# A change to a kernel

A Trainium2 kernel in Tile for eight cores. Each change is traced through the code before it is run; then its result is given, and at the end why.

## The inputs

From the reference program:

~~~python
D_MODEL = 2048
BATCH = 1
SEQ = 128
DEPTH = 1
DEC_BATCH = 1
DEC_SEQ = 256
PAST_LEN = 128
GRID_W = 64
HEAD_DIM = 128
W_A = D_MODEL // 4
W_B = D_MODEL // 4
W_C = D_MODEL // 4
W_D = D_MODEL // 4
N_HEADS_A = W_A // HEAD_DIM
N_HEADS_B = W_B // HEAD_DIM
N_GROUPS_D = 4
GROUP_D = W_D // N_GROUPS_D
POOL_WINDOWS = (2, 4, 8, 16)
CHUNK_A = 64
CHUNK_B = 128
CONV_W = 3
D_FF = 5632
EPS = 1e-6
SPLIT_SIZES = (W_A,) * 5 + (W_B,) * 2 + (W_C,) * 3 + (W_D,)
D_IN = sum(SPLIT_SIZES)
SPLIT_POINTS = [int(v) for v in np.cumsum(SPLIT_SIZES)[:-1]]
kernel_name = 'hymba_style_diffusion_hgrn2_sgu_conv_pool_step'
_first_inputs = setup_float32
_narrow_inputs = setup_float32
~~~

The reference program's inputs, by name, type and shape, before any split over the cores:

~~~text
x_prompt: bfloat16 [1, 128, 2048]
x_sample: bfloat16 [1, 256, 2048]
c: bfloat16 [1, 2048]
state_hgrn: bfloat16 [1, 1, 2, 4, 128, 128]
c_ctx: bfloat16 [2048]
w_ada: bfloat16 [1, 2048, 12288]
b_ada: bfloat16 [1, 12288]
norm_mix: bfloat16 [1, 2048]
norm_ffn: bfloat16 [1, 2048]
w_in: bfloat16 [1, 2048, 5632]
lb_logits: bfloat16 [1, 2, 512]
hgrn_norm: bfloat16 [1, 512]
sgu_norm: bfloat16 [1, 512]
w_sgu: bfloat16 [1, 4, 128, 128]
b_sgu: bfloat16 [1, 4, 128]
w_conv_c: bfloat16 [1, 3, 512]
w_pool: bfloat16 [1, 4, 128, 128]
pool_scale: bfloat16 [1, 512]
w_out: bfloat16 [1, 2048, 2048]
w_up: bfloat16 [1, 2048, 11264]
w_conv_ffn: bfloat16 [1, 3, 11264]
w_down: bfloat16 [1, 5632, 2048]
norm_final: bfloat16 [2048]
~~~

## The kernel

This version passes the check below. Parts that the changes do not touch are left out, as marked.

~~~python
import numpy as np
import ml_dtypes
import concourse.bass as bass
import concourse.tile as tile
from concourse import libnrt
from concourse import mybir
BF = mybir.dt.bfloat16
F32 = mybir.dt.float32
U8 = mybir.dt.uint8
AF = mybir.ActivationFunctionType
OP = mybir.AluOpType
AX = mybir.AxisListType
EPS = 1e-6
GROUPS = [list(range(8))]
def input_shard_spec():
    return {}
def _pos_table():
    q = 512
    freq = np.exp(-np.log(10000.0) * np.arange(q, dtype=np.float32) / q).astype(np.float32)
    r = np.arange(4, dtype=np.float32)[:, None] * freq[None]
    c = np.arange(64, dtype=np.float32)[:, None] * freq[None]
    ra = np.concatenate([np.sin(r), np.cos(r)], -1)
    ca = np.concatenate([np.sin(c), np.cos(c)], -1)
    ta = ra.T.reshape(8, 128, 4).transpose(1, 0, 2).reshape(128, 32)
    tb = ca.T.reshape(8, 128, 64).transpose(1, 0, 2).reshape(128, 512)
    return np.concatenate([ta, tb], 1).astype(ml_dtypes.bfloat16)
def _band(T, w):
    m = np.zeros((T, T), np.float32)
    for t in range(T):
        lo, hi = max(t - w // 2, 0), min(t + w // 2, T)
        m[t, lo:hi] = 1.0 / (hi - lo)
        m[t, t] -= 1.0
    return m.T
def _band_table():
    out = np.zeros((4, 128, 640), np.float32)
    for g, w in enumerate((2, 4, 8, 16)):
        out[g, :, :128] = _band(128, w)
        b = _band(256, w)
        out[g, :, 128:384] = b[:128]
        out[g, :, 384:640] = b[128:]
    return out.reshape(512, 640).astype(ml_dtypes.bfloat16)
LEVELS = (1, 2, 4, 8, 16, 32, 64)
def _mask_table():
    i = np.arange(128)
    out = np.zeros((128, 7, 128), np.uint8)
    for n, m in enumerate(LEVELS):
        same = (i[:, None] // (2 * m)) == (i[None, :] // (2 * m))
        other = (i[:, None] // m) != (i[None, :] // m)
        out[:, n, :] = (same & other)
    return out.reshape(128, 7 * 128)
def view(t, off, dims):
    a = t[:]
    return bass.AP(a.tensor, a.offset + off, [list(a.ap[0])] + [list(d) for d in dims])
def kernel(tc, ins, outs):
    nc = tc.nc
    V, S, G, T = nc.vector, nc.scalar, nc.gpsimd, nc.tensor
# ... lines 57 to 59 left out
    identd = nc.inline_tensor(np.eye(128, dtype=np.float32).astype(ml_dtypes.bfloat16), name="ident_tab")
    wq = []
    hold = []
    def wload(out, in_, eng=None):
        i = (eng or nc.sync).dma_start(out, in_)
        if hold:
            tc.add_manual_dep(i.ins, hold.pop().ins.name,
                              mybir.DependencyInfo(mybir.DependencyClass.Sync, mybir.DependencyReason.DATA),
                              reason="hold")
        if len(wq) >= 3:
            tc.add_manual_dep(i.ins, wq[-3].ins.name,
                              mybir.DependencyInfo(mybir.DependencyClass.Sync, mybir.DependencyReason.DATA),
                              reason="pace")
        wq.append(i)
        return i
    import contextlib
    es = contextlib.ExitStack()
    with es:
        pers = es.enter_context(tc.tile_pool(name="pers", bufs=1))
        psb = es.enter_context(tc.tile_pool(name="psb", bufs=5, space=bass.MemoryType.PSUM))
        pst = es.enter_context(tc.tile_pool(name="pst", bufs=3, space=bass.MemoryType.PSUM))
        def big():
            return psb.tile([128, 512], F32, name="big")
        def sml():
            return pst.tile([128, 512], F32, name="sml")
        def bigb():
            return psb.tile([128, 1024], BF, name="bigb", tag="big")
        def smlb():
            return pst.tile([128, 1024], BF, name="smlb", tag="sml")
        ET = mybir.EngineType
        man = tc.manual_schedule(engines={ET.PE, ET.DVE, ET.Activation, ET.SP, ET.Pool})
        man.__enter__()
        warm = pers.tile([128, 512], BF, name="warm")
        V.memset(warm[:], 0.0)
        epst = pers.tile([128, 1], F32, name="epst")
        V.memset(epst[:], EPS)
        scr = pers.tile([128, 2], F32, name="scr")
        V.memset(scr[:], 0.0)
        ident = pers.tile([128, 128], BF, name="ident")
        nc.sync.dma_start(ident[:], identd[:])
        vp = pers.tile([32, 128], BF, name="vp")
        vb = pers.tile([8, 256], BF, name="vb")
        vw = pers.tile([3, 2, 704], BF, name="vw")
        vwc = pers.tile([3, 2, 64], BF, name="vwc")
        vh = pers.tile([6, 128], BF, name="vh")
        def table(fn):
            S.activation(scr[:, 1:2], scr[:, 0:1], fn)
        early_cm = tc.tile_pool(name="early", bufs=1)
        early = early_cm.__enter__()
        xna = early.tile([128, 3, 2048], BF, name="xna", tag="xh")
# ... lines 110 to 115 left out
        post = early.tile([128, 544], BF, name="post")
# ... lines 117 to 123 left out
        kap = hd % 2
        oth = 1 - kap
        pair = pid // 4
        def heat(n):
            ps = big()
            for _ in range(n):
                T.matmul(ps[:], warm[:, 0:128], warm[:])
        heat(7)
        e1 = early.tile([128, 8, 8], F32, name="e1")
        cc1 = tc.collective(replica_groups=GROUPS, shared_outs=[e1[:]], sems=1)
        cc = cc1.__enter__()
        ones = pers.tile([128, 128], BF, name="ones")
        G.memset(ones[:], 1.0)
        ones32 = pers.tile([128, 128], F32, name="ones32")
        G.memset(ones32[:], 1.0)
        mhalf = pers.tile([128, 3], F32, name="mhalf")
# ... lines 140 to 144 left out
        wa1 = early.tile([128, 16, 2, 256], BF, name="wa1", tag="wa1")
# ... lines 146 to 148 left out
        win = early.tile([128, 16, 3, 256], BF, name="win")
# ... lines 150 to 163 left out
        def rsqrt3(ssq, n, name, pool, dt=F32):
            t = pool.tile([128, 3], F32, name=name + "_t")
            V.tensor_scalar(t[:], ssq, 1.0 / n, EPS, OP.mult, OP.add)
            r = pool.tile([128, 3], dt, name=name + "_r")
            G.tensor_tensor(r[:], t[:], mhalf[:], OP.pow)
            return r
        def rsqrt3a(ssq, n, name, pool, dt=F32):
            t = pool.tile([128, 3], F32, name=name + "_t")
            S.activation(t[:], ssq, AF.Sqrt, bias=epst[:], scale=1.0 / n)
            r = pool.tile([128, 3], dt, name=name + "_r")
            with nc.allow_low_precision(reason="row factor enters a bf16 matmul"):
                V.reciprocal(r[:], t[:])
            return r
        xT = early.tile([128, 16, 384], BF, name="xT", tag="xTm")
        posx = early.tile([128, 2, 8, 2, 64], BF, name="posx", tag="posx")
        for c in range(2):
            V.tensor_copy(posx[:, c], view(post, c * 2, [[4, 8], [1, 2], [0, 64]]))
        id32 = pers.tile([128, 128], F32, name="id32")
# ... lines 182 to 200 left out
        def squares(c):
            for k in range(16):
                sl = xT[:, k, c * 128:(c + 1) * 128]
                T.matmul(gram[:, c * 128:(c + 1) * 128], sl, sl, start=(k == 0), stop=(k == 15))
# ... lines 205 to 213 left out
        vpT = pers.tile([128, 48], F32, name="vpT")
        V.tensor_copy(vpT[:], vps[:, 0:48])
        vbT = vpT[:, 32:48].rearrange("p (j m) -> p m j", j=2)
        cvT = pers.tile([128, 32], BF, name="cvT")
        S.activation(cvT[:], vpT[:, 0:32], AF.Silu)
        table(AF.Sqrt)
        cvk = cvT[:].rearrange("p (v k) -> p k v", v=2)
        squares(0)
        gd = early.tile([128, 3, 128], F32, name="gd", tag="gd")
        V.tensor_tensor(gd[:], gram[:, 0:384].rearrange("p (c t) -> p c t", c=3),
                        id32[:].unsqueeze(1).to_broadcast([128, 3, 128]), OP.mult)
        ssq1 = early.tile([128, 3], F32, name="ssq1")
        V.reduce_sum(ssq1[:], gd[:], axis=AX.X)
        r1 = rsqrt3a(ssq1[:], 2048.0, "r1", early, BF)
        mp = sml()
        def gemv1(m, g):
            for k in range(g * 4, g * 4 + 4):
                for j in range(2):
                    mj = m * 2 + j
                    T.matmul(mp[:, mj * 2:mj * 2 + 2], wa1[:, k, m, j * 128:(j + 1) * 128], cvk[:, k, :],
                             start=(m == 1 and k == 0 and j == 0), stop=(m == 0 and k == 15 and j == 1))
        for g in range(4):
            gemv1(1, g)
# ... lines 237 to 240 left out
            T.matmul(rps[:, c * 128:(c + 1) * 128], r1[:, c:c + 1].to_broadcast([128, 128]), ident[:])
        for g in range(2, 4):
            gemv1(0, g)
        heat(12)
        rb1 = early.tile([128, 384], BF, name="rb1")
        S.copy(rb1[:], rps[:, 0:384])
        hT = early.tile([128, 16, 384], BF, name="hT", tag="xh")
        def norm_h(g, E=V):
            E.tensor_tensor(hT[:, g * 4:(g + 1) * 4, :], xT[:, g * 4:(g + 1) * 4, :],
                            rb1[:].unsqueeze(1).to_broadcast([128, 4, 384]), OP.mult)
        norm_h(0)
        pay1 = early.tile([128, 2, 2, 2], F32, name="pay1")
        V.tensor_tensor(pay1[:], mp[:, 0:8].rearrange("p (m j v) -> p m j v", m=2, v=2),
                        vbT[:, 0:2, :].unsqueeze(3).to_broadcast([128, 2, 2, 2]), OP.add)
        ipay = V.scalar_tensor_tensor(pay1[:, 1], pay1[:, 1], 1.0,
                                      vbT[:, 6, :].unsqueeze(2).to_broadcast([128, 2, 2]), OP.add, OP.mult)
        norm_h(1)
        norm_h(2)
        cc.remote_dma_broadcast_einops(e1[:], pay1[:].rearrange("p m j v -> p (m j v)"), remote_sem=cc.sems[0],
                                       repeat="R p f -> S p R f")
        norm_h(3, G)
        cc.wait_inc(cc.sems[0], 16, acquire=[e1[:]])
        cc1.__exit__(None, None, None)
        xown = pers.tile([128, 2, 384], BF, name="xown")
        G.tensor_copy(xown[:], xT[:, bass.ds(pid * 2, 2), :])
        Z0 = early.tile([128, 2, 384], F32, name="Z0")
        Z1 = early.tile([128, 2, 384], BF, name="Z1")
        Z2 = early.tile([128, 2, 384], BF, name="Z2")
        zs0 = early.tile([128, 384], F32, name="zs0")
        zs1 = early.tile([128, 384], BF, name="zs1")
        zs2 = early.tile([128, 384], BF, name="zs2")
        mine = early.tile([128, 2, 384], BF, name="mine")
        md_s = early.tile([128, 384], BF, name="md_s")
        e2 = early.tile([128, 8, 4], F32, name="e2")
        mo = early.tile([128, 2, 8, 384], BF, name="mo", tag="wa1")
        ccm = tc.collective(replica_groups=GROUPS, sems=7,
                            shared_outs=[Z0[:], Z1[:], Z2[:], mine[:], e2[:], mo[:, 0], mo[:, 1]])
        cx = ccm.__enter__()
        def send(dst, src, sem, flip, roles=(0, 1)):
            for arm in tc.SwitchCoreId([ET.Pool], n=128):
                r = arm.logical % 8
                if r % 2 not in roles:
                    continue
                phys = libnrt.logical_to_physical_core_id(arm.logical - r + (r ^ flip), arm.node_id_4)
                peer = libnrt.PhysicalAddress.from_phys(phys, node_id=arm.node_id_4)
                cx.remote_dma(dst((r >> 1) & 1), src, remote_sem=cx.sems[sem], pid=peer.pnc, routing_id=peer.rid,
                              dma_engine_mask=libnrt.get_dma_mask_from_physical(int(arm) % 128, phys))
# ... lines 288 to 293 left out
        maskt = early.tile([128, 7, 128], U8, name="maskt")
        gq(maskt[:], maskd[:].rearrange("p (l s) -> p l s", l=7))
        wsgu = early.tile([128, 128], BF, name="wsgu")
        gq(wsgu[:], ins["w_sgu"][0].rearrange("g c o -> (g c) o")[bass.ds(hd * 128, 128), :])
        s0 = early.tile([128, 2, 128], BF, name="s0")
        wpool = early.tile([128, 128], BF, name="wpool")
        bsg = early.tile([128, 128], BF, name="bsg")
        band = early.tile([128, 640], BF, name="band")
        nfb = pers.tile([128, 256], BF, name="nfb")
        def more_operands():
            gq(wpool[:], ins["w_pool"][0].rearrange("g c o -> (g c) o")[bass.ds(hd * 128, 128), :])
            gq(band[:], bandd[bass.ds(hd * 128, 128), :])
            gq(s0[:], ins["state_hgrn"][0, 0].rearrange("d h k v -> (h k) d v")[bass.ds(hd * 128, 128), :, :])
            gq(bsg[:], ins["b_sgu"][0, bass.ds(hd, 1), :].to_broadcast([128, 128]))
            gq(nfb[:], ins["norm_final"][bass.ds(pid * 256, 256)].unsqueeze(0).to_broadcast([128, 256]))
        wout = pers.tile([128, 16, 256], BF, name="wout")
# ... lines 310 to 312 left out
        wa2 = early.tile([128, 16, 3, 256], BF, name="wa2")
        wa3 = pers.tile([128, 16, 256], BF, name="wa3")
# ... lines 315 to 320 left out
        for first, n in ((0, 2), (2, 2)):
            for m in (1, 0):
                wt = pers.tile([128, 16, n * 128], BF, name=f"wup{m}_{first}")
                wupt[first, m] = wt
                for q in range(n):
                    wup[m * 5 + first + q] = (wt, q)
        def load_up(first, n, ms=(1, 0)):
            for m in ms:
                wt = wupt[first, m]
                for g in range(4):
                    wload(wt[:, g * 4:(g + 1) * 4, :],
                          wupv[:, g * 4:(g + 1) * 4, bass.ds(pid * 704 + m * 5632 + first * 128, n * 128)])
        KB = early.tile([128, 8, 2, 384], BF, name="KB", tag="xTm")
        QB = early.tile([128, 2, 384], BF, name="QB", tag="posx")
        k0 = early.tile([128, 384], BF, name="k0")
        q0 = early.tile([128, 384], BF, name="q0")
        Fm = [early.tile([128, 2, 384 // m], F32, name=f"F{m}") for m in LEVELS + (128,)]
        vg = early.tile([128, 384], BF, name="vg")
        pc = early.tile([128, 387], F32, name="pc")
        G.memset(pc[:], 0.0)
        st = early.tile([128, 4], F32, name="st")
        G.memset(st[:], 0.0)
        stout = pers.tile([128, 2, 128], BF, name="stout")
        G.memset(stout[:], 0.0)
        def blk(s, k, z, half):
            T.matmul(z[:, 0:384], win[:, k, s, bass.ds(half * 128, 128)], hT[:, k, :], start=(k == 0), stop=(k == 15))
        zP, zO = big(), big()
        for k in range(16):
            R, j = k // 2, k % 2
            for v, (lo, hi) in enumerate(((0, 128), (128, 384))):
                sc, sh = e1[:, R, 4 + j * 2 + v:5 + j * 2 + v], e1[:, R, j * 2 + v:1 + j * 2 + v]
                if k % 3 == 0 and k < 15:
                    S.activation(hT[:, k, lo:hi], hT[:, k, lo:hi], AF.Identity, bias=sh, scale=sc)
                else:
                    V.tensor_scalar(hT[:, k, lo:hi], hT[:, k, lo:hi], sc, sh, OP.mult, OP.add)
        for k in range(16):
            blk(0, k, zP, oth)
            if k % 2:
                blk(0, k // 2, zO, kap)
        V.tensor_copy(zs0[:], zP[:, 0:384])
        send(lambda q: Z0[:, q], zs0[:], 0, 2)
        cx.wait_inc(cx.sems[0], 16, acquire=[Z0[:]])
        more_operands()
        for k in range(8, 16):
            blk(0, k, zO, kap)
        def sel(t, off, m):
            return view(t, off, [[2 * m, 384 // (2 * m)], [384 + m, 2], [1, m]])
        def unsel(t, off, m):
            return view(t, off + m, [[2 * m, 384 // (2 * m)], [384 - m, 2], [1, m]])
        def kstep(E, n):
            m = LEVELS[n]
            E.tensor_tensor(sel(KB, (n + 1) * 768, m), sel(KB, n * 768, m),
                            view(Fm[n], 1, [[2, 192 // m], [384 // m - 1, 2], [0, m]]), OP.mult)
            E.tensor_copy(unsel(KB, (n + 1) * 768, m), unsel(KB, n * 768, m))
        def fstep(n):
            f4 = Fm[n][:].rearrange("p d (b h) -> p d b h", h=2)
            V.tensor_tensor(Fm[n + 1][:], f4[:, :, :, 0], f4[:, :, :, 1], OP.mult)
        z1 = big()
        with tc.If(role == 0) as cmp:
            table(AF.Sigmoid)
            own, rcv = bass.ds(kap, 1), bass.ds(oth, 1)
            zo1 = zO[:, 0:384].unsqueeze(1)
            S.activation(Fm[0][:, own, :], zo1, AF.Sigmoid)
            S.activation(Fm[0][:, rcv, :], Z0[:, rcv, :], AF.Sigmoid)
            S.activation(KB[:, 0, own, :], zo1, AF.Sigmoid, scale=-1.0)
            S.activation(KB[:, 0, rcv, :], Z0[:, rcv, :], AF.Sigmoid, scale=-1.0)
            zq = z1
            for k in range(16):
                blk(1, k, zq, kap)
            fstep(0)
            fstep(1)
            kstep(V, 0)
            kstep(V, 1)
            kstep(G, 2)
        with cmp.Else():
            table(AF.Gelu_apprx_tanh)
            S.copy(Z0[:, bass.ds(kap, 1), :], zO[:, 0:384].unsqueeze(1))
            S.activation(vg[:], Z0[:, 0, :], AF.Gelu_apprx_tanh)
            uP = z1
            for k in range(16):
                blk(1, k, uP, oth)
            vsq = early.tile([128, 384], BF, name="vsq")
            V.tensor_tensor(vsq[:], vg[:], vg[:], OP.mult)
            sp = sml()
            for c in range(3):
                T.matmul(sp[:, c:c + 1], vsq[:, c * 128:(c + 1) * 128], ones[:, 0:1])
            V.tensor_copy(st[:, 0:3], sp[:, 0:3])
            S.copy(zs1[:], uP[:, 0:384])
            send(lambda q: Z1[:, q], zs1[:], 1, 2)
        cx.remote_dma_broadcast_einops(e2[:], st[:], remote_sem=cx.sems[4], repeat="R p f -> S p R f")
        cx.wait_inc(cx.sems[4], 16, acquire=[e2[:]])
        vqT = pers.tile([128, 56], F32, name="vqT")
        def columns():
            vqs = smlb()
            for i in range(10):
                T.transpose(vqs[:, 4 * i:4 * i + 3], vw[:, i // 5, (i % 5) * 128:(i % 5 + 1) * 128], ident[0:3, 0:3])
            T.transpose(vqs[:, 40:43], vwc[:].rearrange("t m c -> t (m c)"), ident[0:3, 0:3])
            T.transpose(vqs[:, 48:54], vh[:, :], ident[0:6, 0:6])
            V.tensor_copy(vqT[:, 0:44].rearrange("p (i t) -> p i t", t=4)[:, :, 0:3],
                          vqs[:, 0:44].rearrange("p (i t) -> p i t", t=4)[:, :, 0:3])
            V.tensor_copy(vqT[:, 48:54], vqs[:, 48:54])
        with tc.If(role == 0) as cmp:
            table(AF.Sigmoid)
            V.tensor_tensor(QB[:, 1, :], zq[:, 0:384], Fm[0][:, 0, :], OP.mult)
            V.tensor_tensor(QB[:, 0, :], zq[:, 0:384], Fm[0][:, 1, :], OP.mult)
            S.copy(q0[:], zq[:, 0:384])
            V.tensor_tensor(k0[:], KB[:, 0, 0, :], KB[:, 0, 1, :], OP.add)
            for n in range(2, 7):
                fstep(n)
            kstep(G, 3)
            kstep(G, 4)
            AT = early.tile([128, 3, 128], BF, name="AT")
            Vn = early.tile([128, 3, 128], BF, name="Vn")
            sgm = early.tile([128, 384], F32, name="sgm")
            gsg = early.tile([128, 384], F32, name="gsg")
            yP, yO = big(), big()
            todo = [(k, yP, oth) for k in range(16)] + [(k, yO, kap) for k in range(16)]
            def fill(cnt):
                for _ in range(cnt):
                    if not todo:
                        return
                    k, z, half = todo.pop(0)
                    blk(2, k, z, half)
                    if k == 15 and half is oth:
                        S.copy(zs2[:], z[:, 0:384])
                        send(lambda q: Z2[:, q], zs2[:], 2, 2)
                        cx.wait_inc(cx.sems[2], 16, acquire=[Z2[:]])
                        for n in range(5, 7):
                            kstep(G, n)
                    elif k == 15:
                        S.copy(Z2[:, bass.ds(kap, 1), :], z[:, 0:384].unsqueeze(1))
                        S.activation(sgm[:], Z2[:, 1, :], AF.Sigmoid)
            def merge(n, sp):
                m = LEVELS[n]
                s3 = sp[:, 0:384].rearrange("p (c t) -> p c t", c=3)
                if m <= 16:
                    V.copy_predicated(AT[:], maskt[:, n, :].unsqueeze(1).to_broadcast([128, 3, 128]), s3)
                else:
                    for b in range(0, 128, 2 * m):
                        S.copy(AT[b:b + m, :, b + m:b + 2 * m], s3[b:b + m, :, b + m:b + 2 * m])
                        S.copy(AT[b + m:b + 2 * m, :, b:b + m], s3[b + m:b + 2 * m, :, b:b + m])
            fill(5)
            last = None
            for n, m in enumerate(LEVELS):
                nb = 128 // (2 * m)
                sp = sml()
                for c in range(3):
                    for h in (1, 0):
                        T.matmul(view(sp, c * 128 + h * m, [[2 * m, nb], [1, m]]), KB[:, n, 1 - h, c * 128:(c + 1) * 128],
                                 view(QB, h * 384 + c * 128 + h * m, [[2 * m, nb], [1, m]]))
                V.tensor_tensor(sel(QB, 0, m), sel(QB, 0, m),
                                view(Fm[n], 384 // m + 1, [[2, 192 // m], [-384 // m - 1, 2], [0, m]]), OP.mult)
                if n == 0:
                    sd = sml()
                    for c in range(3):
                        T.matmul(sd[:, c * 128:(c + 1) * 128], k0[:, c * 128:(c + 1) * 128], q0[:, c * 128:(c + 1) * 128])
                    V.tensor_tensor(AT[:], sd[:, 0:384].rearrange("p (c t) -> p c t", c=3),
                                    ident[:].unsqueeze(1).to_broadcast([128, 3, 128]), OP.mult)
                    columns()
                if last is not None:
                    merge(*last)
                last = (n, sp)
                fill(5)
            merge(*last)
            vps2 = smlb()
            for c in range(3):
                T.transpose(vps2[:, c * 128:(c + 1) * 128], Z2[:, 0, c * 128:(c + 1) * 128], ident[:])
            S.copy(Vn[:], vps2[:, 0:384].rearrange("p (c t) -> p c t", c=3))
            table(AF.Sqrt)
            qf2 = early.tile([128, 128], BF, name="qf2")
            qb2 = early.tile([128, 128], BF, name="qb2")
            V.tensor_scalar(qf2[:], QB[:, 1, 256:384], Fm[7][:, 0, 1:2], None, OP.mult)
            V.tensor_scalar(qb2[:], QB[:, 0, 128:256], Fm[7][:, 1, 2:3], None, OP.mult)
            sx = sml()
            T.matmul(sx[:, 0:128], KB[:, 7, 0, 128:256], QB[:, 1, 256:384])
            T.matmul(sx[:, 128:256], KB[:, 7, 1, 256:384], QB[:, 0, 128:256])
            ATx = early.tile([128, 2, 128], BF, name="ATx")
            V.tensor_copy(ATx[:], sx[:, 0:256].rearrange("p (c t) -> p c t", c=2))
            O = big()
            T.matmul(O[:, 128:256], s0[:, 0, :], QB[:, 1, 128:256], start=True, stop=False)
            T.matmul(O[:, 128:256], s0[:, 1, :], qb2[:], start=False, stop=False)
            T.matmul(O[:, 128:256], Vn[:, 2, :], ATx[:, 1, :], start=False, stop=False)
            T.matmul(O[:, 128:256], Vn[:, 1, :], AT[:, 1, :], start=False, stop=True)
            T.matmul(O[:, 256:384], s0[:, 0, :], qf2[:], start=True, stop=False)
            T.matmul(O[:, 256:384], s0[:, 1, :], QB[:, 0, 256:384], start=False, stop=False)
            T.matmul(O[:, 256:384], Vn[:, 1, :], ATx[:, 0, :], start=False, stop=False)
            T.matmul(O[:, 256:384], Vn[:, 2, :], AT[:, 2, :], start=False, stop=True)
            T.matmul(O[:, 0:128], Vn[:, 0, :], AT[:, 0, :])
            osq = early.tile([128, 384], BF, name="osq")
            S.activation(osq[:], O[:, 0:384], AF.Square)
            V.scalar_tensor_tensor(gsg[:], Z2[:, 1, :], vqT[:, 48:49], sgm[:], OP.mult, OP.mult)
            so3 = sml()
            for c in range(3):
                T.matmul(so3[:, c:c + 1], osq[:, c * 128:(c + 1) * 128], ones[:, 0:1])
            ks = smlb()
            T.transpose(ks[:, 0:128], KB[:, 7, 0, 0:128], ident[:])
            T.transpose(ks[:, 128:256], KB[:, 7, 1, 0:128], ident[:])
            on = early.tile([128, 384], F32, name="on", tag="gd")
            V.tensor_tensor(on[:], O[:, 0:384], gsg[:], OP.mult)
            ro = rsqrt3a(so3[:, 0:3], 128.0, "ro", early, BF)
            rop = sml()
            for c in range(3):
                T.matmul(rop[:, c * 128:(c + 1) * 128], ro[:, c:c + 1].to_broadcast([128, 128]), ident[:])
            V.tensor_tensor(mine[:, 1, :], on[:], rop[:, 0:384], OP.mult)
            kN = early.tile([128, 2, 128], BF, name="kN")
            S.copy(kN[:], ks[:, 0:256].rearrange("p (c t) -> p c t", c=2))
            sps = sml()
            T.matmul(sps[:, 0:128], kN[:, 0, :], Vn[:, 0, :])
            T.matmul(sps[:, 128:256], kN[:, 1, :], Vn[:, 0, :])
            S.copy(stout[:], sps[:, 0:256].rearrange("p (c t) -> p c t", c=2))
            cx.wait_inc(cx.sems[3], 16, acquire=[mine[:, 0]])
        with cmp.Else():
            table(AF.Gelu_apprx_tanh)
            cx.wait_inc(cx.sems[1], 16, acquire=[Z1[:]])
            uO = big()
            for k in range(16):
                blk(1, k, uO, kap)
            S.copy(Z1[:, bass.ds(kap, 1), :], uO[:, 0:384].unsqueeze(1))
            columns()
            wps = smlb()
# ... lines 541 to 543 left out
            wsT = early.tile([128, 128], BF, name="wsT")
            V.tensor_copy(wsT[:], wps[:, 0:128])
            ssv = early.tile([128, 3], F32, name="ssv")
            V.reduce_sum(ssv[:], view(e2, 4, [[1, 3], [8, 4]]), axis=AX.X)
            rv = rsqrt3(ssv[:], 512.0, "rv", early)
            wP = big()
            for k in range(16):
                blk(2, k, wP, oth)
            S.copy(zs2[:], wP[:, 0:384])
            yp = sml()
            for c in range(3):
                T.matmul(yp[:, c * 128:(c + 1) * 128], Z1[:, 1, c * 128:(c + 1) * 128], wpool[:])
            yN = early.tile([128, 3, 128], BF, name="yN")
            V.tensor_copy(yN[:], yp[:, 0:384].rearrange("p (c t) -> p c t", c=3))
            wO = big()
            for k in range(4):
                blk(2, k, wO, kap)
            dp = sml()
            T.matmul(dp[:, 0:128], yN[:, 0, :], band[:, 0:128])
            T.matmul(dp[:, 128:384], yN[:, 1, :], band[:, 128:384], start=True, stop=False)
            T.matmul(dp[:, 128:384], yN[:, 2, :], band[:, 384:640], start=False, stop=True)
            for k in range(4, 16):
                blk(2, k, wO, kap)
            S.activation(md_s[:], dp[:, 0:384], AF.Copy, scale=vqT[:, 50:51])
            send(lambda q: Z2[:, q], zs2[:], 2, 2)
            cx.wait_inc(cx.sems[2], 16, acquire=[Z2[:]])
            send(lambda q: mine[:, 0], md_s[:], 3, 1, roles=(1,))
            V.tensor_tensor(pc[:, 1:129], Z0[:, 1, 0:128], Z1[:, 0, 0:128], OP.mult)
            V.tensor_tensor(pc[:, 130:386], Z0[:, 1, 128:384], Z1[:, 0, 128:384], OP.mult)
            c1 = early.tile([128, 385], F32, name="c1")
            S.activation(c1[:], pc[:, 1:386], AF.Copy, scale=vqT[:, 52:53])
            V.scalar_tensor_tensor(c1[:], pc[:, 0:385], vqT[:, 51:52], c1[:], OP.mult, OP.add)
            V.scalar_tensor_tensor(c1[:], pc[:, 2:387], vqT[:, 53:54], c1[:], OP.mult, OP.add)
            vN = early.tile([128, 3, 128], BF, name="vN")
            for c in range(3):
                V.tensor_scalar(vN[:, c, :], wps[:, 128 + c * 128:256 + c * 128], rv[:, c:c + 1], None, OP.mult)
            mx = sml()
            for c in range(3):
                T.matmul(mx[:, c * 128:(c + 1) * 128], vN[:, c, :], wsT[:])
            t1 = early.tile([128, 3, 128], F32, name="t1")
            V.scalar_tensor_tensor(t1[:], mx[:, 0:384].rearrange("p (c t) -> p c t", c=3), vqT[:, 49:50],
                                   bsg[:].unsqueeze(1).to_broadcast([128, 3, 128]), OP.mult, OP.add)
            S.copy(Z2[:, bass.ds(kap, 1), :], wO[:, 0:384].unsqueeze(1))
            ug = early.tile([128, 384], F32, name="ug")
            S.activation(ug[:], Z2[:, 0, :], AF.Gelu_apprx_tanh)
            mc = early.tile([128, 384], BF, name="mc")
            V.tensor_tensor(mc[:, 0:128], c1[:, 0:128], Z2[:, 1, 0:128], OP.mult)
            V.tensor_tensor(mc[:, 128:384], c1[:, 129:385], Z2[:, 1, 128:384], OP.mult)
            G.tensor_copy(mine[:, 0, :], mc[:])
            V.tensor_tensor(mine[:, 1, :], t1[:].rearrange("p c t -> p (c t)"), ug[:], OP.mult)
        for i in range(2):
            cx.remote_dma_broadcast_einops(mo[:, i], mine[:, i, :], remote_sem=cx.sems[5 + i], repeat="R p f -> S p R f")
        mark = pers.tile([128, 2], F32, name="mark")
        hold.append(G.memset(mark[:, 0:1], 0.0))
        load_up(0, 2, (1,))
        for i in range(2):
            cx.wait_inc(cx.sems[5 + i], 16, acquire=[mo[:, i]])
        ccm.__exit__(None, None, None)
        def gemv2(ps, m, g, first, last):
            for k in range(g * 4, g * 4 + 4):
                for j in range(2):
                    mj = m * 2 + j
                    T.matmul(ps[:, mj * 2:mj * 2 + 2], wa2[:, k, m, j * 128:(j + 1) * 128], cvk[:, k, :],
                             start=(first and k == 0 and j == 0), stop=(last and k == 15 and j == 1))
        mp2 = sml()
        for m in range(3):
            for g in range(4):
                gemv2(mp2, m, g, m == 0, m == 2)
                if g % 2:
                    heat(1)
        order = [(0, R) for R in range(8)] + [(1, R) for R in range(8)]
        m2s = [big(), big()]
        def s2_half(half):
            for j in range(2):
                for i, R in half:
                    kt = ((12, 8), (0, 4))[i][R % 2] + R // 2
                    T.matmul(m2s[j][:, 0:384], wout[:, kt, j * 128:(j + 1) * 128], mo[:, i, R, :],
                             start=((i, R) == order[0]), stop=((i, R) == order[-1]))
        s2_half(order[:8])
        md = pers.tile([128, 3, 2, 2], F32, name="md")
        V.tensor_tensor(md[:], mp2[:, 0:12].rearrange("p (m j v) -> p m j v", m=3, v=2),
                        vbT[:, 2:5, :].unsqueeze(3).to_broadcast([128, 3, 2, 2]), OP.add)
        a2 = pers.tile([128, 2, 2], F32, name="a2")
        V.scalar_tensor_tensor(a2[:], md[:, 2], 1.0, vbT[:, 7, :].unsqueeze(2).to_broadcast([128, 2, 2]),
                               OP.add, OP.mult)
        ag = pers.tile([128, 2, 2], F32, name="ag")
        V.tensor_tensor(ag[:], md[:, 0], a2[:], OP.mult)
        xa = pers.tile([128, 2, 384], F32, name="xa")
        SG = ((0, 128), (128, 384))
        for j in range(2):
            for v, (lo, hi) in enumerate(SG):
                S.activation(xa[:, j, lo:hi], xown[:, j, lo:hi], AF.Copy, scale=a2[:, j, v:v + 1])
        x1 = pers.tile([128, 2, 384], F32, name="x1")
        pay2f = [pers.tile([128, 193], F32, name="pay2a"), pers.tile([128, 193], F32, name="pay2b")]
        pays = pers.tile([128, 4], F32, name="pays")
# ... lines 639 to 641 left out
        x1q = pers.tile([128, 2, 384], BF, name="x1q")
        s2_half(order[8:])
        for j in range(2):
# ... lines 645 to 648 left out
            for v, (lo, hi) in enumerate(SG):
                V.scalar_tensor_tensor(x1[:, j, lo:hi], m2s[j][:, lo:hi], md[:, 0, j, v:v + 1], xown[:, j, lo:hi],
                                       OP.mult, OP.add)
            S.activation(x1q[:, j, :], x1[:, j, :], AF.Square)
        table(AF.Sqrt)
        sp1 = sml()
        for c in range(3):
            for j in range(2):
                T.matmul(sp1[:, c:c + 1], x1q[:, j, c * 128:(c + 1) * 128], ones[:, 0:1], start=(j == 0), stop=(j == 1))
        V.tensor_copy(pays[:, 0:3], sp1[:, 0:3])
        heat(2)
        early_cm.__exit__(None, None, None)
        late = es.enter_context(tc.tile_pool(name="late", bufs=1, reuse_waits="tile"))
        wdn = late.tile([128, 5, 8, 256], BF, name="wdn")
        wdn5 = late.tile([128, 4, 256], BF, name="wdn5")
        e3f = [late.tile([128, 8, 193], F32, name="e3a"), late.tile([128, 8, 193], F32, name="e3b")]
        e3 = [e3f[0][:].bitcast(BF), e3f[1][:].bitcast(BF)]
        e3s = late.tile([128, 8, 4], F32, name="e3s")
        with tc.collective(replica_groups=GROUPS, shared_outs=[e3f[0][:], e3f[1][:], e3s[:]], sems=3) as cc:
# ... lines 668 to 671 left out
            for j in range(2):
                cc.wait_inc(cc.sems[j], 16, acquire=[e3f[j][:]])
            cc.wait_inc(cc.sems[2], 16, acquire=[e3s[:]])
        load_up(0, 2, (0,))
        load_up(2, 2)
        for g in range(4):
            wload(wa3[:, g * 4:(g + 1) * 4, :], wada[:, g * 4:(g + 1) * 4, 5, bass.ds(pid * 256, 256)])
        for m in (1, 0):
            wt = late.tile([128, 16, 128], BF, name=f"wup{m}_4")
            wupt[4, m] = wt
            wup[m * 5 + 4] = (wt, 0)
        load_up(4, 1)
        wupc = late.tile([128, 16, 2, 64], BF, name="wupc")
        for m in range(2):
            for g in range(2):
                wload(wupc[:, g * 8:(g + 1) * 8, m, :], wupv[:, g * 8:(g + 1) * 8, bass.ds(pid * 704 + m * 5632 + 640, 64)])
        wdv = ins["w_down"][0].rearrange("(r f) c -> r f c", r=8)
        for R in range(8):
            wload(wdn[:, :, R, :], wdv[R, 0:640, bass.ds(pid * 256, 256)].rearrange("(i p) c -> p i c", p=128))
# ... lines 691 to 693 left out
        rb2 = late.tile([128, 384], F32, name="rb2")
        x1n = late.tile([128, 3, 256], F32, name="x1n")
        def residual_columns():
                for c in range(3):
                    ps = sml()
                    for j in range(2):
                        T.transpose(ps[:, j * 128:(j + 1) * 128], x1[:, j, c * 128:(c + 1) * 128], id32[:])
                    S.copy(x1n[:, c, :], ps[:, 0:256])
        def row_scale():
            rps2 = sml()
            for c in range(3):
                T.matmul(rps2[:, c * 128:(c + 1) * 128], r2[:, c:c + 1].to_broadcast([128, 128]), ident[:])
            S.copy(rb2[:], rps2[:, 0:384])
        def tap(t, i):
            return vqT[:, 4 * i + t:4 * i + t + 1]
        wsum = pers.tile([128, 11], F32, name="wsum")
        V.reduce_sum(wsum[:], vqT[:, 0:44].rearrange("p (i t) -> p i t", t=4)[:, :, 0:3], axis=AX.X)
        work = es.enter_context(tc.tile_pool(name="work", bufs=2, reuse_waits="tile"))
        eact = late.tile([128, 5, 8, 384], BF, name="eact")
        eact5 = late.tile([64, 8, 384], BF, name="eact5")
        g2b = pers.tile([128, 2, 256], F32, name="g2b")
        def ffn_gate():
# ... lines 716 to 720 left out
            g2 = pers.tile([128, 2, 2], F32, name="g2")
            V.tensor_tensor(g2[:], mp3[:, 0:4].rearrange("p (j v) -> p j v", v=2),
                            vbT[:, 5, :].unsqueeze(2).to_broadcast([128, 2, 2]), OP.add)
            dgg = pers.tile([128, 2, 2, 128], BF, name="dgg")
# ... lines 725 to 728 left out
        def ffn_gate_rows(dgg):
            gps = sml()
            T.matmul(gps[:], ones[:], dgg[:].rearrange("p v j c -> p (v j c)"))
            S.copy(g2b[:], gps[:].rearrange("p (v c) -> p v c", v=2))
        ups = {}
        def up_half(i, z, j):
            for R in range(8):
                k = R * 2 + j
                if i < 10:
                    wt, q = wup[i]
                    w = wt[:, k, q * 128:(q + 1) * 128]
                else:
                    w = wupc[:, k, :, :].rearrange("p m c -> p (m c)")
                T.matmul(z[:, 0:386], w, e3[j][:, R, 0:386], start=(k == 0), stop=(k == 15))
        def up_begin(i):
            ups[i] = big()
            up_half(i, ups[i], 0)
        def up_tile(i, second=True):
            u = work.tile([128, 388], F32, name="u", bufs=3)
# ... lines 748 to 754 left out
            cb = work.tile([128, 2], F32, name="cb", bufs=4)
            V.tensor_scalar(cb[:], z[:, 384:386], wsum[:, i:i + 1], None, OP.mult)
            t = work.tile([128, 386], F32, name="t", bufs=4)
# ... lines 758 to 761 left out
        acts = [late.tile([128, 384], BF, name=f"act{i}") for i in range(5)] + [late.tile([64, 384], BF, name="act5")]
        SEG = ((0, 128, 0, 0), (128, 384, 130, 1))
        est = late.tile([128, 8, 256], BF, name="est")
        with tc.collective(replica_groups=GROUPS, shared_outs=[eact[:, i] for i in range(5)] + [eact5[:], est[:]], sems=7) as cc:
            with tc.manual_schedule(engines={ET.PE, ET.Activation, ET.DVE}):
                up_begin(5)
                up_begin(0)
                ssq2 = pers.tile([128, 3], F32, name="ssq2")
# ... lines 770 to 775 left out
                for i in (0, 1, 2, 3, 5, 4):
                    if i == 3:
                        dgg = ffn_gate()
                    if i == 5:
# ... lines 780 to 782 left out
                        sgt = work.tile([128, 384], F32, name="sgt")
# ... lines 784 to 793 left out
                    sgt = work.tile([128, 384], F32, name="sgt")
# ... lines 795 to 807 left out
            for i in range(5):
                cc.wait_inc(cc.sems[i], 16, acquire=[eact[:, i]])
            cc.wait_inc(cc.sems[5], 16, acquire=[eact5[:]])
            cc.wait_inc(cc.sems[6], 16, acquire=[est[:]])
        so = outs[2][0, 0].rearrange("d h k v -> k h d v")
        for h in range(4):
            nc.sync.dma_start(so[:, h], est[:, 2 * h, :].rearrange("p (d v) -> p d v", d=2))
        fin = [late.tile([128, 8, 129], F32, name=f"fin{c}") for c in range(2)] \
            + [late.tile([128, 8, 65], F32, name=f"fin{c}") for c in (2, 3)]
        outv = [outs[0][0], outs[1][0, 0:128, :], outs[1][0, 128:256, :]]
        e5m = late.tile([128, 4, 384], BF, name="e5m")
        ssf = late.tile([128, 2], F32, name="ssf")
        def down(y, c, lo, n, parts, first, last):
            sl = slice(c * 128, (c + 1) * 128)
            seq = [(i, R) for i in parts for R in range(8 if i < 5 else 4)]
            for q, (i, R) in enumerate(seq):
                lhs = eact[:, i, R, sl] if i < 5 else e5m[:, R, sl]
                rhs = wdn[:, i, R, lo:lo + n] if i < 5 else wdn5[:, R, lo:lo + n]
                T.matmul(y[:, 0:n], lhs, rhs, start=first and q == 0, stop=last and q == len(seq) - 1)
        def residual(y, slot, c, lo, n, cc):
            x2 = work.tile([128, 256], F32, name="x2")
            V.tensor_tensor(x2[:, 0:n], y[:, 0:n], g2b[:, min(c, 1), lo:lo + n], OP.mult)
            V.tensor_tensor(x2[:, 0:n], x2[:, 0:n], x1n[:, c, lo:lo + n], OP.add)
            pf = work.tile([128, 129], F32, name="pf")
            V.tensor_tensor(pf[:, 0:n // 2].bitcast(BF), x2[:, 0:n], nfb[:, lo:lo + n], OP.mult)
            jk = work.tile([128, 256], F32, name="jk")
            S.activation(jk[:, 0:n], x2[:, 0:n], AF.Square, accum_out=pf[:, n // 2:n // 2 + 1])
            cc.remote_dma_broadcast_einops(fin[slot][:], pf[:, 0:n // 2 + 1], remote_sem=cc.sems[slot],
                                           repeat="R p f -> S p R f")
        def factor(sm):
            rr = work.tile([128, 1], F32, name="rr")
            S.activation(rr[:], sm, AF.Sqrt, bias=epst[:], scale=1.0 / 2048.0)
            V.reciprocal(rr[:], rr[:])
            return rr
        def finish(c):
            sm = work.tile([128, 1], F32, name="sm")
            V.reduce_sum(sm[:], fin[c][:, :, 128], axis=AX.X)
            rr = factor(sm[:])
            yo = work.tile([128, 8, 256], BF, name="yo")
            for hf in range(2):
                V.tensor_scalar(yo[:, hf * 4:(hf + 1) * 4, :], fin[c][:, hf * 4:(hf + 1) * 4, 0:128].bitcast(BF), rr[:], None, OP.mult)
                nc.sync.dma_start(outv[c][:, hf * 1024:(hf + 1) * 1024],
                                  yo[:, hf * 4:(hf + 1) * 4, :].rearrange("p r c -> p (r c)"))
        with tc.collective(replica_groups=GROUPS, shared_outs=[f[:] for f in fin], sems=4) as cc, \
# ... lines 852 to 864 left out
            down(yb, 2, 128, 128, (0, 1, 2, 3, 5, 4), True, True)
            cc.wait_inc(cc.sems[0], 16, acquire=[fin[0][:]])
            finish(0)
            residual(ya, 2, 2, 0, 128, cc)
            residual(yb, 3, 2, 128, 128, cc)
            cc.wait_inc(cc.sems[1], 16, acquire=[fin[1][:]])
            finish(1)
            for h in range(2):
                cc.wait_inc(cc.sems[2 + h], 16, acquire=[fin[2 + h][:]])
                V.reduce_sum(ssf[:, h:h + 1], fin[2 + h][:, :, 64], axis=AX.X)
            sm = work.tile([128, 1], F32, name="sm")
            V.tensor_tensor(sm[:], ssf[:, 0:1], ssf[:, 1:2], OP.add)
            rr = factor(sm[:])
            yo = work.tile([128, 8, 256], BF, name="yo")
            def piece(h, lo):
                return yo[:, lo:lo + 4, h * 128:(h + 1) * 128], fin[2 + h][:, lo:lo + 4, 0:64].bitcast(BF)
# ... lines 881 to 891 left out
~~~

## The check

Each version is built for the chip and then run in the instruction-level simulator with its race detector on. The run must end, and the outputs must be finite and agree with the reference within bounds. A version can fail by a data race, a semaphore race, a deadlock, NaN or inf, wrong values, a read of memory that it has not written, or a refusal by the build. The simulator fills memory that was never written with NaN and refuses most reads of bytes that still belong to an earlier tile. Tile gives a tile its slot at its first write; tiles of one tag take their slots in the order in which the code first writes them, while other ready work may be reordered; a deadlock over slots is found when the kernel is built. The race detector takes semaphore waits and drains, with what follows from them, as order. Queue order serves between TensorE's matmuls and transposes, except in the row-tile case below; on another engine it does not order a compute instruction's write after an earlier compute instruction's read, whatever the distance. It also counts as data races, when nothing orders them, two engines on one PSUM bank and 32-partition quadrant, reads included; two matmuls from different row tiles of one tiling mode into one bank and quadrant; and two Pool instructions in which different Q7 cores both read or both write the same 16 partitions, the cores being counted from each operand's start partition. A wait on an engine's compute instruction covers its earlier compute instructions. Most reads of SBUF or PSUM bytes last written under another tensor's name are refused, padding included.

## Change 1, to the kernel above

~~~diff
--- before.py
+++ after.py
@@ -66,8 +66,8 @@
             tc.add_manual_dep(i.ins, hold.pop().ins.name,
                               mybir.DependencyInfo(mybir.DependencyClass.Sync, mybir.DependencyReason.DATA),
                               reason="hold")
-        if len(wq) >= 3:
-            tc.add_manual_dep(i.ins, wq[-3].ins.name,
+        if len(wq) >= 4:
+            tc.add_manual_dep(i.ins, wq[-4].ins.name,
                               mybir.DependencyInfo(mybir.DependencyClass.Sync, mybir.DependencyReason.DATA),
                               reason="pace")
         wq.append(i)
@@ -76,7 +76,8 @@
     es = contextlib.ExitStack()
     with es:
         pers = es.enter_context(tc.tile_pool(name="pers", bufs=1))
-        psb = es.enter_context(tc.tile_pool(name="psb", bufs=5, space=bass.MemoryType.PSUM))
+        psb = es.enter_context(tc.tile_pool(name="psb", bufs=4, space=bass.MemoryType.PSUM))
+        psx = es.enter_context(tc.tile_pool(name="psx", bufs=1, space=bass.MemoryType.PSUM))
         pst = es.enter_context(tc.tile_pool(name="pst", bufs=3, space=bass.MemoryType.PSUM))
         def big():
             return psb.tile([128, 512], F32, name="big")
@@ -241,7 +242,7 @@
             T.matmul(rps[:, c * 128:(c + 1) * 128], r1[:, c:c + 1].to_broadcast([128, 128]), ident[:])
         for g in range(2, 4):
             gemv1(0, g)
-        heat(12)
+        heat(9)
         rb1 = early.tile([128, 384], BF, name="rb1")
         S.copy(rb1[:], rps[:, 0:384])
         hT = early.tile([128, 16, 384], BF, name="hT", tag="xh")
@@ -349,7 +350,7 @@
             R, j = k // 2, k % 2
             for v, (lo, hi) in enumerate(((0, 128), (128, 384))):
                 sc, sh = e1[:, R, 4 + j * 2 + v:5 + j * 2 + v], e1[:, R, j * 2 + v:1 + j * 2 + v]
-                if k % 3 == 0 and k < 15:
+                if k in (0, 3, 6, 8, 11, 13):
                     S.activation(hT[:, k, lo:hi], hT[:, k, lo:hi], AF.Identity, bias=sh, scale=sc)
                 else:
                     V.tensor_scalar(hT[:, k, lo:hi], hT[:, k, lo:hi], sc, sh, OP.mult, OP.add)
@@ -390,8 +391,6 @@
             fstep(0)
             fstep(1)
             kstep(V, 0)
-            kstep(V, 1)
-            kstep(G, 2)
         with cmp.Else():
             table(AF.Gelu_apprx_tanh)
             S.copy(Z0[:, bass.ds(kap, 1), :], zO[:, 0:384].unsqueeze(1))
@@ -410,6 +409,14 @@
         cx.remote_dma_broadcast_einops(e2[:], st[:], remote_sem=cx.sems[4], repeat="R p f -> S p R f")
         cx.wait_inc(cx.sems[4], 16, acquire=[e2[:]])
         vqT = pers.tile([128, 56], F32, name="vqT")
+        def gemv2(ps, m, g, first, last):
+            for k in range(g * 4, g * 4 + 4):
+                for j in range(2):
+                    mj = m * 2 + j
+                    T.matmul(ps[:, mj * 2:mj * 2 + 2], wa2[:, k, m, j * 128:(j + 1) * 128], cvk[:, k, :],
+                             start=(first and k == 0 and j == 0), stop=(last and k == 15 and j == 1))
+        mp2 = psx.tile([128, 512], F32, name="mp2")
+        T.matmul(mp2[:, 16:18], warm[:, 0:128], warm[:, 0:2])
         def columns():
             vqs = smlb()
             for i in range(10):
@@ -424,9 +431,11 @@
             V.tensor_tensor(QB[:, 1, :], zq[:, 0:384], Fm[0][:, 0, :], OP.mult)
             V.tensor_tensor(QB[:, 0, :], zq[:, 0:384], Fm[0][:, 1, :], OP.mult)
             S.copy(q0[:], zq[:, 0:384])
+            kstep(V, 1)
+            fstep(2)
+            fstep(3)
             V.tensor_tensor(k0[:], KB[:, 0, 0, :], KB[:, 0, 1, :], OP.add)
-            for n in range(2, 7):
-                fstep(n)
+            kstep(G, 2)
             kstep(G, 3)
             kstep(G, 4)
             AT = early.tile([128, 3, 128], BF, name="AT")
@@ -459,7 +468,7 @@
                     for b in range(0, 128, 2 * m):
                         S.copy(AT[b:b + m, :, b + m:b + 2 * m], s3[b:b + m, :, b + m:b + 2 * m])
                         S.copy(AT[b + m:b + 2 * m, :, b:b + m], s3[b + m:b + 2 * m, :, b:b + m])
-            fill(5)
+            fill(9)
             last = None
             for n, m in enumerate(LEVELS):
                 nb = 128 // (2 * m)
@@ -471,6 +480,8 @@
                 V.tensor_tensor(sel(QB, 0, m), sel(QB, 0, m),
                                 view(Fm[n], 384 // m + 1, [[2, 192 // m], [-384 // m - 1, 2], [0, m]]), OP.mult)
                 if n == 0:
+                    for q in range(4, 7):
+                        fstep(q)
                     sd = sml()
                     for c in range(3):
                         T.matmul(sd[:, c * 128:(c + 1) * 128], k0[:, c * 128:(c + 1) * 128], q0[:, c * 128:(c + 1) * 128])
@@ -480,7 +491,7 @@
                 if last is not None:
                     merge(*last)
                 last = (n, sp)
-                fill(5)
+                fill(4)
             merge(*last)
             vps2 = smlb()
             for c in range(3):
@@ -496,6 +507,7 @@
             T.matmul(sx[:, 128:256], KB[:, 7, 1, 256:384], QB[:, 0, 128:256])
             ATx = early.tile([128, 2, 128], BF, name="ATx")
             V.tensor_copy(ATx[:], sx[:, 0:256].rearrange("p (c t) -> p c t", c=2))
+            V.scalar_tensor_tensor(gsg[:], Z2[:, 1, :], vqT[:, 48:49], sgm[:], OP.mult, OP.mult)
             O = big()
             T.matmul(O[:, 128:256], s0[:, 0, :], QB[:, 1, 128:256], start=True, stop=False)
             T.matmul(O[:, 128:256], s0[:, 1, :], qb2[:], start=False, stop=False)
@@ -506,9 +518,12 @@
             T.matmul(O[:, 256:384], Vn[:, 1, :], ATx[:, 0, :], start=False, stop=False)
             T.matmul(O[:, 256:384], Vn[:, 2, :], AT[:, 2, :], start=False, stop=True)
             T.matmul(O[:, 0:128], Vn[:, 0, :], AT[:, 0, :])
+            for g in range(4):
+                gemv2(mp2, 0, g, True, False)
             osq = early.tile([128, 384], BF, name="osq")
-            S.activation(osq[:], O[:, 0:384], AF.Square)
-            V.scalar_tensor_tensor(gsg[:], Z2[:, 1, :], vqT[:, 48:49], sgm[:], OP.mult, OP.mult)
+            oc = early.tile([128, 384], F32, name="oc")
+            V.tensor_copy(oc[:], O[:, 0:384])
+            V.tensor_tensor(osq[:], oc[:], oc[:], OP.mult)
             so3 = sml()
             for c in range(3):
                 T.matmul(so3[:, c:c + 1], osq[:, c * 128:(c + 1) * 128], ones[:, 0:1])
@@ -516,7 +531,7 @@
             T.transpose(ks[:, 0:128], KB[:, 7, 0, 0:128], ident[:])
             T.transpose(ks[:, 128:256], KB[:, 7, 1, 0:128], ident[:])
             on = early.tile([128, 384], F32, name="on", tag="gd")
-            V.tensor_tensor(on[:], O[:, 0:384], gsg[:], OP.mult)
+            V.tensor_tensor(on[:], oc[:], gsg[:], OP.mult)
             ro = rsqrt3a(so3[:, 0:3], 128.0, "ro", early, BF)
             rop = sml()
             for c in range(3):
@@ -546,6 +561,12 @@
             ssv = early.tile([128, 3], F32, name="ssv")
             V.reduce_sum(ssv[:], view(e2, 4, [[1, 3], [8, 4]]), axis=AX.X)
             rv = rsqrt3(ssv[:], 512.0, "rv", early)
+            V.tensor_tensor(pc[:, 1:129], Z0[:, 1, 0:128], Z1[:, 0, 0:128], OP.mult)
+            V.tensor_tensor(pc[:, 130:386], Z0[:, 1, 128:384], Z1[:, 0, 128:384], OP.mult)
+            c1 = early.tile([128, 385], F32, name="c1")
+            S.activation(c1[:], pc[:, 1:386], AF.Copy, scale=vqT[:, 52:53])
+            V.scalar_tensor_tensor(c1[:], pc[:, 0:385], vqT[:, 51:52], c1[:], OP.mult, OP.add)
+            V.scalar_tensor_tensor(c1[:], pc[:, 2:387], vqT[:, 53:54], c1[:], OP.mult, OP.add)
             wP = big()
             for k in range(16):
                 blk(2, k, wP, oth)
@@ -562,18 +583,8 @@
             T.matmul(dp[:, 0:128], yN[:, 0, :], band[:, 0:128])
             T.matmul(dp[:, 128:384], yN[:, 1, :], band[:, 128:384], start=True, stop=False)
             T.matmul(dp[:, 128:384], yN[:, 2, :], band[:, 384:640], start=False, stop=True)
-            for k in range(4, 16):
+            for k in range(4, 8):
                 blk(2, k, wO, kap)
-            S.activation(md_s[:], dp[:, 0:384], AF.Copy, scale=vqT[:, 50:51])
-            send(lambda q: Z2[:, q], zs2[:], 2, 2)
-            cx.wait_inc(cx.sems[2], 16, acquire=[Z2[:]])
-            send(lambda q: mine[:, 0], md_s[:], 3, 1, roles=(1,))
-            V.tensor_tensor(pc[:, 1:129], Z0[:, 1, 0:128], Z1[:, 0, 0:128], OP.mult)
-            V.tensor_tensor(pc[:, 130:386], Z0[:, 1, 128:384], Z1[:, 0, 128:384], OP.mult)
-            c1 = early.tile([128, 385], F32, name="c1")
-            S.activation(c1[:], pc[:, 1:386], AF.Copy, scale=vqT[:, 52:53])
-            V.scalar_tensor_tensor(c1[:], pc[:, 0:385], vqT[:, 51:52], c1[:], OP.mult, OP.add)
-            V.scalar_tensor_tensor(c1[:], pc[:, 2:387], vqT[:, 53:54], c1[:], OP.mult, OP.add)
             vN = early.tile([128, 3, 128], BF, name="vN")
             for c in range(3):
                 V.tensor_scalar(vN[:, c, :], wps[:, 128 + c * 128:256 + c * 128], rv[:, c:c + 1], None, OP.mult)
@@ -583,6 +594,14 @@
             t1 = early.tile([128, 3, 128], F32, name="t1")
             V.scalar_tensor_tensor(t1[:], mx[:, 0:384].rearrange("p (c t) -> p c t", c=3), vqT[:, 49:50],
                                    bsg[:].unsqueeze(1).to_broadcast([128, 3, 128]), OP.mult, OP.add)
+            for k in range(8, 16):
+                blk(2, k, wO, kap)
+            for g in range(4):
+                gemv2(mp2, 0, g, True, False)
+            S.activation(md_s[:], dp[:, 0:384], AF.Copy, scale=vqT[:, 50:51])
+            send(lambda q: Z2[:, q], zs2[:], 2, 2)
+            cx.wait_inc(cx.sems[2], 16, acquire=[Z2[:]])
+            send(lambda q: mine[:, 0], md_s[:], 3, 1, roles=(1,))
             S.copy(Z2[:, bass.ds(kap, 1), :], wO[:, 0:384].unsqueeze(1))
             ug = early.tile([128, 384], F32, name="ug")
             S.activation(ug[:], Z2[:, 0, :], AF.Gelu_apprx_tanh)
@@ -595,22 +614,11 @@
             cx.remote_dma_broadcast_einops(mo[:, i], mine[:, i, :], remote_sem=cx.sems[5 + i], repeat="R p f -> S p R f")
         mark = pers.tile([128, 2], F32, name="mark")
         hold.append(G.memset(mark[:, 0:1], 0.0))
-        load_up(0, 2, (1,))
+        load_up(0, 2)
         for i in range(2):
             cx.wait_inc(cx.sems[5 + i], 16, acquire=[mo[:, i]])
         ccm.__exit__(None, None, None)
-        def gemv2(ps, m, g, first, last):
-            for k in range(g * 4, g * 4 + 4):
-                for j in range(2):
-                    mj = m * 2 + j
-                    T.matmul(ps[:, mj * 2:mj * 2 + 2], wa2[:, k, m, j * 128:(j + 1) * 128], cvk[:, k, :],
-                             start=(first and k == 0 and j == 0), stop=(last and k == 15 and j == 1))
-        mp2 = sml()
-        for m in range(3):
-            for g in range(4):
-                gemv2(mp2, m, g, m == 0, m == 2)
-                if g % 2:
-                    heat(1)
+        heat(4)
         order = [(0, R) for R in range(8)] + [(1, R) for R in range(8)]
         m2s = [big(), big()]
         def s2_half(half):
@@ -620,6 +628,9 @@
                     T.matmul(m2s[j][:, 0:384], wout[:, kt, j * 128:(j + 1) * 128], mo[:, i, R, :],
                              start=((i, R) == order[0]), stop=((i, R) == order[-1]))
         s2_half(order[:8])
+        for m in (2, 1):
+            for g in range(4):
+                gemv2(mp2, m, g, False, m == 1)
         md = pers.tile([128, 3, 2, 2], F32, name="md")
         V.tensor_tensor(md[:], mp2[:, 0:12].rearrange("p (m j v) -> p m j v", m=3, v=2),
                         vbT[:, 2:5, :].unsqueeze(3).to_broadcast([128, 3, 2, 2]), OP.add)
@@ -672,7 +683,6 @@
             for j in range(2):
                 cc.wait_inc(cc.sems[j], 16, acquire=[e3f[j][:]])
             cc.wait_inc(cc.sems[2], 16, acquire=[e3s[:]])
-        load_up(0, 2, (0,))
         load_up(2, 2)
         for g in range(4):
             wload(wa3[:, g * 4:(g + 1) * 4, :], wada[:, g * 4:(g + 1) * 4, 5, bass.ds(pid * 256, 256)])
~~~

### Trace

1. Hunks in order.
 - `wload`: pacing edge from `wq[-3]` to `wq[-4]`.
 - Pools: `psb` from 5 to 4 banks, new `psx` of 1, `pst` 3.
 - `heat(12)` to `heat(9)`; a new ScalarE/VectorE split of the `hT` modulation.
 - First If: `kstep(V, 1)` and `kstep(G, 2)` leave for the second If.
 - `gemv2` and `mp2` move before the second If; `mp2` goes to `psx`, first written by a dummy matmul on columns 16:18.
 - Role 0: `fstep(2)`, `fstep(3)` early, `fstep` 4 to 6 at n == 0; `fill(9)`, then `fill(4)`; `gsg` earlier; `gemv2(mp2, 0, ...)`; new tile `oc`.
 - Else arm: `pc`/`c1` earlier; `md_s`, both sends and the `sems[2]` wait later; `gemv2` for m = 0.
 - After: `load_up(0, 2)` whole, `heat(4)`, `gemv2` for m = 2 and 1 after `s2_half`; the later `load_up(0, 2, (0,))` is removed.

2. PSUM total. Each tile is 128 x 512 fp32, or 1024 bf16, that is 2 KiB, one bank. 4 + 1 + 3 = 8 banks, exactly what exists.

3. Does `big` starve with four slots? Around the Ifs the order is zP, zO, z1, then role 0's yP, yO, O, then uO, wP, wO. zP is freed by `V.tensor_copy(zs0[:], zP...)`. zO's last reads lie in the first If. z1's last reads are at the head of role 0's second arm. So yP takes the fourth slot, yO reuses zP's and O reuses zO's. uO, wP and wO are the Else arm's; with z1 they make four of four. The `heat(4)` tile and two `m2s` make three. In the FFN, `up_begin(5)` and `up_begin(0)` are visible; the rest of `up_tile` is left out, so its peak is not proved. The last phase shows `ya` and `yb`; what precedes them is left out.

4. Does `sml` starve in the Else arm? `dp` now stays live past `mx`. `wps` is held until `vN`; `yp` is freed by the `yN` copy; `dp` is held until `md_s`. `mx` then takes `yp`'s slot: wps, dp, mx, three of three. `vN` reads `wps` without needing `mx`, and the `md_s` read of `dp` does not need it either. No cycle arises. In role 0 at n == 0, `sp`, `sd` and the `vqs` of `columns()` are three, and `sd` is freed by the `AT` product.

5. `mp2` bits. The dummy sets bits on columns 16:18. Each arm then runs m = 0: k = 0, j = 0 has `start=True` and clears the bank in all four quadrants, writing columns 0:2. j = 1 goes to columns 2:4 with clear bits and overwrites; k = 1 to 15 accumulate. After the If, m = 2 starts on columns 8:12 with `first=False`: the bits are clear, so k = 0 overwrites. m = 1 does so on 4:8, and the last one has `stop=True`. The Trainium skill on PSUM gives this per-element rule: a matmul without the first flag overwrites where its bit is clear. A core runs one arm, so the clear happens once. `md` reads columns 0:12, all written. No other tile uses the `psx` bank, so no other group clears it.

6. Operands of the moved `gemv2`. `cvk` is set long before. `wa2` is declared before the Ifs; its load lies in left-out lines. No printed line after the old call position loads it. Its reads precede `early_cm.__exit__`.

7. Recurrence. The first If leaves Fm[1], Fm[2] and KB[1]. The second If: `kstep(V, 1)` reads KB[1], Fm[1] and writes KB[2]. `fstep(2)` and `fstep(3)` give Fm[3], Fm[4]. `kstep(G, 2)`, 3 and 4 read Fm[2], Fm[3], Fm[4] and give KB[3] to KB[5]. At n = 0 `fstep` 4, 5, 6 give Fm[5] to Fm[7]. Is any `kstep(G, 5)` issued earlier? `fill(9)` emits items 1 to 9; n = 0 makes 13, n = 1 makes 17. Item 16 (k == 15 of yP) falls at n = 1, after Fm[5] and Fm[6]. KB[6] and KB[7] are thus emitted before n = 6 and `sx`. Level n = 2 reads KB[2] from VectorE, n = 3 KB[3]; the tile dependencies carry VectorE to Pool.

8. Does all of `todo` run? 9 + 7 x 4 = 37 against 32 items: the final item falls at n = 5 (9 + 24 = 33). So `sgm` and `Z2[:, kap]` are written before the transposes and before the moved `gsg`. Its `vqT[:, 48:49]` comes from `columns()` at n = 0.

9. `oc`: VectorE reads one PSUM input, then squares SBUF into bf16, an elementwise output. `on` reads `oc`. The ScalarE reader of O's bank is gone, so one engine reads it after the PE writes.

10. Else arm moves. `pc` reads `Z0[:, 1]` and `Z1[:, 0]`: Z0 was acquired on `sems[0]` and copied in the first If; Z1 is acquired on `sems[1]` at the arm's head, with its own half written by `S.copy(Z1[:, bass.ds(kap, 1), :]...)` before. `vqT` is ready from `columns()`. The block stays after `pc`'s memset, its pad columns 0, 129 and 386 untouched.

11. Semaphores. `sems[2]`: each arm still sends to flip 2 before waiting 16, with `zs2` written by ScalarE from wP. `sems[3]`: role 1 sends `md_s` after its `sems[2]` wait; role 0 waits last. Role 1 needs nothing for that which role 0 sends only after its own `sems[3]` wait, so no ring forms. The old wait moves with its `acquire=[Z2[:]]` ahead of `S.copy(Z2...)` and `ug`; no earlier Z2 read was added.

12. Loads. The `hold` edge is popped by the first load of `load_up(0, 2)`. Eight loads fill `wup1_0` and `wup0_0`, tiles of `pers`, each named piece once. Pacing four back still points to earlier loads only. `wup` readers come later. The `hT` split covers each k once: six on ScalarE, ten on VectorE.

13. SBUF growth: `oc`, 384 x 4 = 1536 bytes in `early`. The visible `pers` tiles come to about 71,616 bytes (wup 32,768, wout and wa3 8,192 each, small ones 22,464). The visible `early` tiles come to about 139,712 with `oc` (win and wa2 24,576 each, wa1 16,384, xh and xTm 12,288 each, the remainder 49,600). Together 211,328 against about 208 KiB: about 1,500 spare if every `pers` tile counts at that moment. Left-out lines may declare more tiles, so the total cannot be closed; this is the residual for a refusal.

14. Weighing. No certain fault was found. The riskiest new access is the split accumulation in `mp2` across the If, closed by the `start=True` of m = 0 in both arms and by the private bank. Remaining doubts are SBUF space with `oc` and the FFN's need of `big` slots, both resting on unseen lines. The forecast is a pass.

Verdict before the run: it passes the check (chance of passing: 70 in 100).

### Result

The version passed the check.

## Why change 1 passed

A near version read memory that it had not written, or went out of bounds:

~~~text
concourse.bass_interp.WorkerFailure: Worker process crashed during simulation: 1 (exit code 1), 3 (exit code 1), 5 (exit code 1), 7 (exit code 1)
Worker 1 raised RuntimeError: Attempt to read data for sbuf tensor F8_465 (id: 67) accessed memory that's uninitialized
(The other workers' errors are in this exception's `raised`, and on stderr.)
~~~

From that version to this one:

~~~diff
--- before.py
+++ after.py
@@ -417,4 +417,5 @@
                              start=(first and k == 0 and j == 0), stop=(last and k == 15 and j == 1))
         mp2 = psx.tile([128, 512], F32, name="mp2")
+        T.matmul(mp2[:, 16:18], warm[:, 0:128], warm[:, 0:2])
         def columns():
             vqs = smlb()
@@ -432,4 +433,6 @@
             S.copy(q0[:], zq[:, 0:384])
             kstep(V, 1)
+            fstep(2)
+            fstep(3)
             V.tensor_tensor(k0[:], KB[:, 0, 0, :], KB[:, 0, 1, :], OP.add)
             kstep(G, 2)
@@ -478,5 +481,5 @@
                                 view(Fm[n], 384 // m + 1, [[2, 192 // m], [-384 // m - 1, 2], [0, m]]), OP.mult)
                 if n == 0:
-                    for q in range(2, 7):
+                    for q in range(4, 7):
                         fstep(q)
                     sd = sml()
@@ -529,5 +532,4 @@
             T.transpose(ks[:, 128:256], KB[:, 7, 1, 0:128], ident[:])
             on = early.tile([128, 384], F32, name="on", tag="gd")
-            heat(1)
             V.tensor_tensor(on[:], oc[:], gsg[:], OP.mult)
             ro = rsqrt3a(so3[:, 0:3], 128.0, "ro", early, BF)
~~~

The recurrence could most easily have broken where the change moves `fstep` later while `kstep` stays early. `kstep(G, n)` multiplies by `Fm[n]`, and only `fstep(n - 1)` writes `Fm[n]` for n ≥ 1. The first If leaves `Fm[0]` to `Fm[2]`. The second If issues `kstep(G, 2)`, `kstep(G, 3)` and `kstep(G, 4)` before the level loop, so `Fm[3]` and `Fm[4]` must come first. `fstep(2)` and `fstep(3)`, placed after `kstep(V, 1)`, write them. `for q in range(4, 7)` then writes `Fm[5]` to `Fm[7]` at n == 0. Their readers come later: beside `fstep` itself and the `QB` products at n == 5 and n == 6, `kstep(G, 5)` and `kstep(G, 6)` follow item 16 of `todo`, emitted at n == 1, and `qf2`/`qb2` follow the loop.

The near version had `for q in range(2, 7)` inside n == 0 instead, after `kstep(G, 3)`. That call reads `Fm[3]`, named `F{m}` with m = 8. The message names `F8_465` as uninitialized, which fits this read; the message does not name the reading instruction, but in the near version `kstep(G, 3)` holds the only read of `Fm[3]` issued ahead of `fstep(2)`. In the kernel before the change, `for n in range(2, 7)` stood ahead of `kstep(G, 3)` and protected it.

The deciding rule, that a tile must be written before it is read, comes from the stated check and the message.

On a chip. No chip run of this version is shown, and a pass in the simulator leaves that open.

The trace in hindsight. The forecast was right. Step 7 decided it: `fstep(2)` and `fstep(3)` give `Fm[3]` and `Fm[4]` before `kstep(G, 3)` and `kstep(G, 4)`, and item 16 falls at n = 1. Step 11 is false for one arm: "each arm still sends ... with `zs2` written by ScalarE from wP". In the role 0 arm `zs2` is copied from `z`, which is `yP`. The order it claims still holds. The sums in step 13 recount to 71,616, 139,712 and 211,328 bytes. Steps 3, 6 and 13 rested partly on left-out lines; the pass settles their doubts about `big` slots and SBUF space. Step 14 called `mp2` the riskiest access, while the near version failed at `F8_465`.

To carry over. When the steps of a recurrence are postponed into a later loop, list for each early consumer left in place which step writes its operand, and check that this step is still issued before it.
